# Hybrid attention and convolution transformer layer with modulation and gated FFN

A Trainium2 kernel in raw Bass, and a series of changes to it. Each change is traced through the code, then its result is given.

The sync engine streams tiles of 2048 columns through the `RAW` = 6 slots of `raw`, each slot with its own `raw_ready` semaphore. Every tile except the `ada` ones is split in two: the scalar engine writes the high part to `w_hi`, the vector engine writes the remainder to `w_lo`, and both buffers rotate through `PARTS` = 3 slots. Activations are split likewise into `act_hi` and `act_lo`, and the tensor engine's `product` sums three matmuls per product in PSUM. `pair` computes a `conv` tile as two column blocks `c` of eight steps `k`. Hand-placed semaphores order all engines: `hi_done` and `lo_done` announce split weights, `w_used` frees a weight slot, and the `xn_` counts announce the normalised input.

## The inputs

The reference program's inputs, by name, type and shape:

~~~text
x: float32 [1, 256, 1024]
c: float32 [1, 1024]
rel_bias: float32 [8, 32]
ada_w: float32 [1, 1024, 6144]
ada_b: float32 [1, 6144]
norm1_g: float32 [1, 1024]
w_in: float32 [1, 1024, 2560]
q_norm_g: float32 [1, 64]
k_norm_g: float32 [1, 64]
conv_dw_w: float32 [1, 31, 512]
conv_dw_b: float32 [1, 512]
conv_norm_g: float32 [1, 512]
conv_norm_b: float32 [1, 512]
w_out: float32 [1, 1024, 1024]
norm2_g: float32 [1, 1024]
w_up: float32 [1, 1024, 5632]
ffn_dw_w: float32 [1, 3, 5632]
ffn_dw_b: float32 [1, 5632]
w_down: float32 [1, 2816, 1024]
~~~

## The kernel

This version passes the check below. Parts that the changes do not touch are left out, as marked.

~~~python
import math
from contextlib import ExitStack
import numpy as np
import concourse.bass as bass
from concourse import mybir
D_MODEL, SEQ = 1024, 256
HEADS, HEAD_DIM = 8, 64
CONV_TAPS, FFN_TAPS = 31, 3
FFN_HIDDEN = 2816
N_BUCKETS, MAX_DISTANCE = 32, 1024
EPS, NEG = 1e-6, -1e30
P = 128
KT = D_MODEL // P
ST = SEQ // P
CT = D_MODEL // 2 // P
FT = FFN_HIDDEN // P
SLOT = 2048
HALF = SLOT // 2
ADA_GROUPS = [(0, 1, 2, 3), (4, 5, 10, 11), (6, 7, 8, 9)]
UP_DOWN = [("up", 0), ("up", 1)]
for _i in range(FT // 2):
    if _i + 1 < FT // 2:
        UP_DOWN += [("up", 2 * _i + 2), ("up", 2 * _i + 3)]
    UP_DOWN += [("down", _i)]
ADA_AFTER = {("conv", 1): 1, ("conv", 2): 1, ("conv", 3): 1, ("qk", 0): 1, ("qk", 1): 1, ("qk", 2): 1, ("qk", 3): 2}
ADA_AT_HEAD = (2, 2, 1)
STREAM = [("ada", k) for k in range(KT)] + [("conv", 0)]
_ada = KT
for _s in [("conv", j) for j in range(1, CT)] + [("qk", j) for j in range(CT)] + [("v", 0), ("v", 1)]:
    STREAM.append(_s)
    for _ in range(ADA_AFTER.get(_s, 0)):
        STREAM.append(("ada", _ada))
        _ada += 1
ADA_LATE = range(_ada, 3 * KT)
STREAM += [("ada", n) for n in ADA_LATE] + [("out", j) for j in range(4)] + UP_DOWN
OUT_TILES = [0, 1, 4, 5, 6, 7, 2, 3]
SPLIT = [x for x in STREAM if x[0] != "ada"]
AT = {x: n for n, x in enumerate(STREAM)}
SP_AT = {x: m for m, x in enumerate(SPLIT)}
RAW, PARTS = 6, 3
COLS = {}
# ... lines 42 to 47 left out
N_COLS = _at
LEAD = 20
TAPS = [(1, i) for i in range(LEAD)]
TAPS += [(t, i - LEAD * (t == 3)) for i in range(LEAD, CONV_TAPS) for t in (1, 3)]
TAPS += [(3, i) for i in range(CONV_TAPS - LEAD, CONV_TAPS)]
PAIR_TAPS = (TAPS.index((1, CONV_TAPS - 1)) + 1, len(TAPS))
MULTS = [(t, i) for t in (0, 2) for i in range(CONV_TAPS)]
MULTS_PER_STEP = 7
def bucket_ranges():
    d = np.arange(SEQ)
    exact = N_BUCKETS // 2
    nf = np.maximum(d, 1).astype(np.float32)
    large = exact + (np.log(nf / np.float32(exact)) / np.float32(math.log(MAX_DISTANCE / exact))
                     * np.float32(N_BUCKETS - exact)).astype(np.int32)
    b = np.where(d < exact, d, np.minimum(large, N_BUCKETS - 1))
    return [(int(v), int(d[b == v][0]), int(d[b == v][-1])) for v in np.unique(b)]
def hymba_layer(nc, stream, x_t, x_rows, cols_in, ada_b_gates, rel_bias, out):
    f32, f32r = mybir.dt.float32, mybir.dt.float32r
    ALU, ACT = mybir.AluOpType, mybir.ActivationFunctionType
    toeplitz_rows = nc.dram_tensor("toeplitz_rows", [HEADS, 384], f32, kind="Internal").ap()
    ctx = ExitStack()
    with ctx:
        def sb(name, shape, dt=f32):
            return ctx.enter_context(nc.sbuf_tensor(name, shape, dt))
        def sem(name):
            return ctx.enter_context(nc.semaphore(name))
        bank = [ctx.enter_context(nc.psum_tensor(f"bank{i}", [P, 512], f32)) for i in range(8)]
# ... lines 75 to 112 left out
        prob = sb("prob", [P, 3, 384])
        prob_t = sb("prob_t", [P, 2, 384])
        peak = sb("peak", [P, 2 * HEADS])
        npeak = sb("npeak", [P, 2 * HEADS])
        total = sb("total", [P, 2 * HEADS])
        rtotal = sb("rtotal", [P, 2 * HEADS])
        ssq2 = sb("ssq2", [P, 2 * ST])
        half2 = sb("half2", [P, ST])
        diag = sb("diag", [P, ST, P])
        rms2 = sb("rms2", [P, ST])
        rinv2 = sb("rinv2", [P, ST])
        tmp = qk
        ug = bias[:, 0:4, :].rearrange("p (t g) s -> p t g s", t=2)
        silu_g = bias[:, 4:6, :]
        hid = bias[:, 6:8, :]
        hid_hi = sb("hid_hi", [P, 4, SEQ], f32r)
        hid_lo = sb("hid_lo", [P, 4, SEQ], f32r)
        eps = sb("eps", [P, 1])
        raw_ready = [sem(f"raw_ready{i}") for i in range(RAW)]
        cols_ready, xt_ready, xr_ready = sem("cols_ready"), sem("xt_ready"), sem("xr_ready")
        gates_b_ready, table_ready = sem("gates_b_ready"), sem("table_ready")
        rows_stored, bias_ready = sem("rows_stored"), sem("bias_ready")
        half_ready, half_hi, half_lo = sem("half_ready"), sem("half_hi"), sem("half_lo")
        pool_step, consts_ready = sem("pool_step"), sem("consts_ready")
        ada_used, w_used = sem("ada_used"), sem("w_used")
        hi_done, lo_done = sem("hi_done"), sem("lo_done")
        silu_c_ready, xsq_ready, ssq_ready, rms_ready = (sem(s) for s in ("silu_c_ready", "xsq_ready", "ssq_ready", "rms_ready"))
        mod_done, mod_rows_ready, mod_cols_ready = sem("mod_done"), sem("mod_rows_ready"), sem("mod_cols_ready")
        mod_cols_read = sem("mod_cols_read")
        gate_bc, gate_ready, gate2_ready = sem("gate_bc"), sem("gate_ready"), sem("gate2_ready")
        xn_full, xn_hi, xn_lo, xn_lo_pool = (sem(s) for s in ("xn_full", "xn_hi", "xn_lo", "xn_lo_pool"))
        sig_ready, glu_ready = sem("sig_ready"), sem("glu_ready")
        tap, tap_mult, pool_tap = sem("tap"), sem("tap_mult"), sem("pool_tap")
        qk_raw, qk_sq_ready, qk_ssq, qk_std, qk_inverted, qk_turned, qk_rs, qk_bc, qk_normed = (
            sem(s) for s in ("qk_raw", "qk_sq_ready", "qk_ssq", "qk_std", "qk_inverted", "qk_turned", "qk_rs", "qk_bc", "qk_normed"))
        v_ready, rinv_ready, xhat_ready, mixed = sem("v_ready"), sem("rinv_ready"), sem("xhat_ready"), sem("mixed")
        scores, biased, peaked, exped, inverted, normed, turned, turned_copied, attended, att_hi, att_lo = (
            sem(s) for s in ("scores", "biased", "peaked", "exped", "inverted", "normed", "turned", "turned_copied",
                             "attended", "att_hi", "att_lo"))
        gn_mean, gn_centred, gn_sq, gn_ssq, gn_std, gn_inverted, gn_turned, gn_rs, gn_bc, gn_scaled, gn_silu, mix_hi, mix_lo = (
            sem(s) for s in ("gn_mean", "gn_centred", "gn_sq", "gn_ssq", "gn_std", "gn_inverted", "gn_turned", "gn_rs", "gn_bc", "gn_scaled",
                             "gn_silu", "mix_hi", "mix_lo"))
        x2_part, x2_left, x2_right, x2_sq, x2_half, x2_std, x2_rs, x2_diag, x2_turned, xn2_full, xn2_hi, xn2_lo, xn2_lo_pool = (
            sem(s) for s in ("x2_part", "x2_left", "x2_right", "x2_sq", "x2_half", "x2_std", "x2_rs", "x2_diag", "x2_turned",
                             "xn2_full", "xn2_hi", "xn2_lo", "xn2_lo_pool"))
        tap2, tap1, tap0, gated, hidden, hid_hi_ready, hid_lo_ready, down_done = (
            sem(s) for s in ("tap2", "tap1", "tap0", "gated", "hidden", "hid_hi_ready", "hid_lo_ready", "down_done"))
        out_part, out_ready, stored = sem("out_part"), sem("out_ready"), sem("stored")
        def col(name, i=0):
            a, _ = COLS[name]
            return cols[:, a + i:a + i + 1]
        def cols_of(name):
            a, n = COLS[name]
            return cols[:, a:a + n]
        def slot(kind, i):
            return raw[:, AT[kind, i] % RAW, :]
        def arrived(eng, kind, i):
            n = AT[kind, i]
            eng.wait_ge(raw_ready[n % RAW], 16 * (n // RAW + 1))
        def parts(m):
            return w_hi[:, m % PARTS, :], w_lo[:, m % PARTS, :]
        def tap_prod(n):
            return xmod[:, n % KT, :]
        POOL_LOWS = 3
        ROWS = [(0, P, P), (P, 384, 0)]
        GN_BANK = (6, 5)
        OUT_BANK = 4
        HIGH_AT_HEAD = {0: SP_AT["out", 0], 2: SP_AT["out", 1], 4: SP_AT["out", 2], 5: SP_AT["out", 3], 6: SP_AT["up", 0]}
        LOW_AT_HEAD = {1: SP_AT["out", 0], 4: SP_AT["out", 1], 5: SP_AT["out", 2], 6: SP_AT["out", 3], 7: SP_AT["up", 0]}
        block = ctx.enter_context(nc.Block())
        @block.sync
        def _(sp):
            sp.dma_start(cols[:, :], cols_in).then_inc(cols_ready, 16)
            for n, (kind, i) in enumerate(STREAM):
                if n >= RAW:
                    k0, i0 = STREAM[n - RAW]
                    if k0 == "ada":
                        sp.wait_ge(ada_used, i0 + 1)
                    else:
                        sp.wait_ge(lo_done, SP_AT[k0, i0] + 1)
                if (kind, i) == ("conv", 0):
                    sp.dma_start(raw[:, n % RAW, 0:HALF], stream[n, :, 0:HALF]).then_inc(half_ready, 16)
                    sp.dma_start(raw[:, n % RAW, HALF:], stream[n, :, HALF:]).then_inc(raw_ready[n % RAW], 16)
                else:
                    sp.dma_start(raw[:, n % RAW, :], stream[n]).then_inc(raw_ready[n % RAW], 16)
                if n == 0:
                    sp.dma_start(xt[:, :, :], x_t).then_inc(xt_ready, 16)
                if (kind, i) == ("v", 1):
                    sp.wait_ge(rows_stored, 16)
                    sp.dma_start(bias[:, :, :], bass.AP(toeplitz_rows.tensor, 0, [[1, P], [384, HEADS], [1, SEQ]])
                                 ).then_inc(bias_ready, 16)
                if (kind, i) == ("qk", 3):
                    sp.dma_start(gates_b[:, :], ada_b_gates).then_inc(gates_b_ready, 16)
                if (kind, i) == ("up", 0):
                    sp.dma_start(xr[:, :, :], x_rows).then_inc(xr_ready, 16)
            for t in range(ST):
                for n in range(2):
                    sp.wait_ge(out_ready, 2 * t + n + 1)
                    sp.dma_start(out[t, :, n * 512:(n + 1) * 512], xmod[:, 4 * t + 2 * n:4 * t + 2 * n + 2, :].rearrange("p a b -> p (a b)")).then_inc(stored, 16)
            sp.wait_ge(stored, 16 * 2 * ST)
        @block.gpsimd
        def _(pool):
            step = [0]
            def chained(ins):
                step[0] += 1
                ins.then_inc(pool_step, 1)
                pool.wait_ge(pool_step, step[0])
# ... lines 220 to 245 left out
            for k in range(POOL_LOWS):
                pool.wait_ge(xn_full, k + 1)
                pool.wait_ge(xn_hi, k + 1)
                nc.gpsimd.tensor_tensor(act_lo[:, k, :], xmod[:, k, :], act_hi[:, k, :].bitcast(f32),
                                        ALU.subtract).then_inc(xn_lo_pool, 1)
            added = 0
            for n, (j, i) in enumerate(MULTS):
# ... lines 253 to 255 left out
                if i >= 2:
                    pool.wait_ge(pool_tap, added)
                nc.gpsimd.tensor_tensor(conv[:, j, :], conv[:, j, :], tap_prod(n), ALU.add).then_inc(pool_tap, 1)
                added += 1
            for g in range(2):
# ... lines 261 to 263 left out
                nc.gpsimd.tensor_tensor(xmod[:, 2 * g:2 * g + 2, :], conv[:, 2 * g:2 * g + 2, :],
                                        conv[:, 2 * g:2 * g + 2, :], ALU.mult).then_inc(gn_sq, 1)
            pool.wait_ge(xr_ready, 16)
            for t in range(ST):
                pool.wait_ge(x2_part, 2 * t + 1)
                nc.gpsimd.tensor_tensor(xr[:, t, 0:512], xr[:, t, 0:512], tmp[:, 2 * t, :], ALU.add).then_inc(x2_left, 1)
            for k in range(1, KT, 2):
                pool.wait_ge(xn2_hi, k + 1)
                nc.gpsimd.tensor_tensor(act_lo[:, k, :], xt[:, k, :], act_hi[:, k, :].bitcast(f32),
                                        ALU.subtract).then_inc(xn2_lo_pool, 1)
        @block.scalar
        def _(act):
            def split_hi(m):
                if m >= len(SPLIT):
                    return
                arrived(act, *SPLIT[m])
                if m >= PARTS:
                    act.wait_ge(w_used, m - PARTS + 1)
                nc.scalar.activation(w_hi[:, m % PARTS, :], slot(*SPLIT[m]), ACT.Copy).then_inc(hi_done, 1)
            act.wait_ge(cols_ready, 16)
            nc.scalar.activation(silu_c[:, :], cols_of("c"), ACT.Silu).then_inc(silu_c_ready, 1)
            act.wait_ge(xt_ready, 16)
            nc.scalar.activation(xmod[:, :, :], xt[:, :, :], ACT.Square).then_inc(xsq_ready, 1)
            act.wait_ge(consts_ready, 1)
            act.wait_ge(ssq_ready, 1)
            nc.scalar.activation(rms[:, :], bank[7][:, 0:SEQ], ACT.Sqrt, scale=1.0 / D_MODEL,
                                 bias=eps[:, :]).then_inc(rms_ready, 1)
            act.wait_ge(half_ready, 16)
            nc.scalar.activation(w_hi[:, 0, 0:HALF], slot(*SPLIT[0])[:, 0:HALF], ACT.Copy).then_inc(half_hi, 1)
            arrived(act, *SPLIT[0])
            nc.scalar.activation(w_hi[:, 0, HALF:], slot(*SPLIT[0])[:, HALF:], ACT.Copy).then_inc(hi_done, 1)
            act.wait_ge(xhat_ready, 1)
            act.wait_ge(mod_cols_read, 2)
            for k in range(KT):
                nc.scalar.activation(act_hi[:, k, :], xt[:, k, :], ACT.Identity, scale=scale[:, 0, k:k + 1],
                                     bias=shift[:, 0, k:k + 1]).then_inc(xn_hi, 1)
            split_hi(1)
            def conv_gate(j):
                act.wait_ge(w_used, SP_AT["conv", j] + 1)
                if j >= 2:
                    act.wait_ge(glu_ready, j - 1)
                nc.scalar.activation(glu_gate[:, j % 2, :], bank[j % 2][:, 0:SEQ], ACT.Sigmoid).then_inc(sig_ready, 1)
                sigs[0] += 1
            def qk_raw_out(j):
                act.wait_ge(w_used, SP_AT["qk", j] + 1)
                nc.scalar.activation(qk[:, j, :], bank[j % 2][:, :], ACT.Copy).then_inc(qk_raw, 1)
                if j >= 2:
                    act.wait_ge(qk_ssq, j - 1)
                nc.scalar.activation(qk_sq[:, j % 2, :], bank[j % 2][:, :], ACT.Square).then_inc(qk_sq_ready, 1)
# ... lines 313 to 323 left out
            def mults(count):
                for n in range(done_mults[0], min(done_mults[0] + count, len(MULTS))):
# ... lines 326 to 333 left out
                    else:
                        if n >= KT:
                            act.wait_ge(pool_tap, sum(k > 0 for _, k in MULTS[:n - KT + 1]))
                        nc.scalar.activation(tap_prod(n), glu[:, j, i:i + SEQ], ACT.Copy, scale=w).then_inc(tap_mult, 1)
                    done_mults[0] = n + 1
            for m in range(SP_AT["v", 1] + 1):
# ... lines 340 to 346 left out
            def exps(h):
                for t, (a, b, _) in enumerate(ROWS):
                    n = 2 * h + t
                    act.wait_ge(peaked, h + 1)
                    nc.scalar.activation(prob[:, h % 3, a:b], prob[:, h % 3, a:b], ACT.Exp, bias=npeak[:, n:n + 1],
                                         accum_out=total[:, n:n + 1]).then_inc(exped, 1)
            def turn_copy(h):
                act.wait_ge(turned, h + 1)
                if h >= 2:
                    act.wait_ge(attended, h - 1)
                nc.scalar.activation(prob_t[:, h % 2, :], bank[2][:, 0:384], ACT.Copy).then_inc(turned_copied, 1)
            def att_hi_part(j):
                act.wait_ge(attended, 2 * j + 2)
                nc.scalar.activation(act_hi[:, j, :], bank[3][:, 0:SEQ], ACT.Copy).then_inc(att_hi, 1)
            def gn_deviation():
                act.wait_ge(gn_ssq, 1)
                nc.scalar.activation(gn_stat[:, :], bank[6][:, 0:ST * 8], ACT.Sqrt, scale=1.0 / 64,
                                     bias=eps[:, :]).then_inc(gn_std, 1)
            def gn_swish():
                for j in range(CT):
                    act.wait_ge(gn_scaled, j + 1)
                    nc.scalar.activation(xmod[:, CT + j, :], conv[:, j, :], ACT.Silu, bias=col("gn_b", j)).then_inc(gn_silu, 1)
            nc.scalar.activation(half2[:, 0:1], eps[:, :], ACT.Exp)
            act.wait_ge(w_used, SP_AT["v", 1] + 1)
            for t in range(ST):
                nc.scalar.activation(v[:, t, :], bank[4 + t][:, :], ACT.Copy).then_inc(v_ready, 1)
            exps(0)
            for h in range(HEADS):
# ... lines 375 to 388 left out
            for i in range(2 * ST):
                act.wait_ge(x2_right if i % 2 else x2_left, i // 2 + 1)
                nc.scalar.activation(xmod[:, 2 * i:2 * i + 2, :].rearrange("p a b -> p (a b)"),
                                     xr[:, i // 2, (i % 2) * 512:(i % 2) * 512 + 512], ACT.Square,
                                     accum_out=ssq2[:, i:i + 1]).then_inc(x2_sq, 1)
                t = i // 2
                if i % 2 == 0:
                    act.wait_ge(x2_sq, i + 1)
                    nc.scalar.activation(half2[:, t:t + 1], ssq2[:, i:i + 1], ACT.Identity, scale=1.0 / D_MODEL,
                                         bias=eps[:, :]).then_inc(x2_half, 1)
                else:
                    act.wait_ge(x2_sq, i + 1)
                    act.wait_ge(x2_half, t + 1)
                    nc.scalar.activation(rms2[:, t:t + 1], ssq2[:, i:i + 1], ACT.Sqrt, scale=1.0 / D_MODEL,
                                         bias=half2[:, t:t + 1]).then_inc(x2_std, 1)
            for n in range(2):
                act.wait_ge(gate_bc, n + 3)
                nc.scalar.activation(gate[:, 1, n * 512:n * 512 + 512], bank[4 + n][:, :], ACT.Copy).then_inc(gate2_ready, 1)
            for k in range(KT):
                act.wait_ge(x2_turned, k - k % 2 + 2)
                nc.scalar.activation(xt[:, k, :], bank[k // 2][:, (k % 2) * SEQ:(k % 2) * SEQ + SEQ], ACT.Identity,
                                     scale=scale[:, 1, k:k + 1], bias=shift[:, 1, k:k + 1]).then_inc(xn2_full, 1)
            split_hi(SP_AT["up", 2])
            def tap_two(t):
                act.wait_ge(w_used, SP_AT["up", t] + 1)
                if t >= 2:
                    act.wait_ge(hidden, t - 1)
                for g in range(2):
                    nc.scalar.activation(ug[:, t % 2, g, :], bank[4 + 2 * (t % 2) + g][:, 0:SEQ], ACT.Identity,
                                         scale=col("ffn_w", (g * FT + t) * FFN_TAPS + 2),
                                         bias=col("ffn_b", g * FT + t)).then_inc(tap2, 1)
            def gate_silu(t):
                act.wait_ge(tap0, 2 * t + 2)
                nc.scalar.activation(silu_g[:, t % 2, :], ug[:, t % 2, 1, :], ACT.Silu).then_inc(gated, 1)
            def hid_high(t):
                act.wait_ge(hidden, t + 1)
                if t >= 4:
                    act.wait_ge(w_used, SP_AT["down", t // 2 - 2] + 1)
                nc.scalar.activation(hid_hi[:, t % 4, :], hid[:, t % 2, :], ACT.Copy).then_inc(hid_hi_ready, 1)
            m0 = SP_AT["up", 0]
            for m in range(m0, len(SPLIT)):
# ... lines 430 to 438 left out
        def _(dve):
            def split_lo(m):
                if m >= len(SPLIT):
                    return
                dve.wait_ge(hi_done, m + 1)
                arrived(dve, *SPLIT[m])
                if m >= PARTS:
                    dve.wait_ge(w_used, m - PARTS + 1)
                nc.vector.tensor_tensor(w_lo[:, m % PARTS, :], slot(*SPLIT[m]),
                                        w_hi[:, m % PARTS, :].bitcast(f32), ALU.subtract).then_inc(lo_done, 1)
            dve.wait_ge(rms_ready, 1)
            nc.vector.reciprocal(rinv[:, :], rms[:, :]).then_inc(rinv_ready, 1)
# ... lines 451 to 456 left out
            def xn_low(k):
                dve.wait_ge(xn_full, k + 1)
                dve.wait_ge(xn_hi, k + 1)
                nc.vector.tensor_tensor(act_lo[:, k, :], xmod[:, k, :], act_hi[:, k, :].bitcast(f32),
                                        ALU.subtract).then_inc(xn_lo, 1)
            def mod_rows_out(which):
                dve.wait_ge(mod_done, 1 + 2 * which)
                nc.vector.tensor_copy(mod_rows[:, :], bank[7 * which][:, :]).then_inc(mod_rows_ready, 1)
            def mod_columns(which, gain, shift_b, scale_b):
                dve.wait_ge(mod_cols_ready, which + 1)
                turned_rows = bank[1 if which == 0 else 4][:, :].rearrange("p (j q r) -> p q j r", j=4, q=4)
                nc.vector.tensor_tensor(shift[:, which, :].rearrange("p (q j) -> p q j", q=2), turned_rows[:, 0:2, :, 0],
                                        cols_of(shift_b).rearrange("p (q j) -> p q j", q=2), ALU.add)
                nc.vector.tensor_tensor(scale[:, which, :].rearrange("p (q j) -> p q j", q=2), turned_rows[:, 2:4, :, 0],
                                        cols_of(scale_b).rearrange("p (q j) -> p q j", q=2), ALU.add).then_inc(mod_cols_read, 1)
                dve.wait_ge(mod_cols_read, 2 * which + 1)
                nc.vector.scalar_tensor_tensor(scale[:, which, :], scale[:, which, :], 1.0, cols_of(gain), ALU.add,
                                               ALU.mult).then_inc(mod_cols_read, 1)
                dve.wait_ge(mod_cols_read, 2 * which + 2)
            mod_rows_out(0)
            dve.wait_ge(half_ready, 16)
            dve.wait_ge(half_hi, 1)
            nc.vector.tensor_tensor(w_lo[:, 0, 0:HALF], slot(*SPLIT[0])[:, 0:HALF],
                                    w_hi[:, 0, 0:HALF].bitcast(f32), ALU.subtract).then_inc(half_lo, 1)
            mod_columns(0, "norm1_g", "sh1_b", "sc1_b")
            dve.wait_ge(xhat_ready, 1)
            for k in range(KT):
                if k == POOL_LOWS:
                    arrived(dve, *SPLIT[0])
                    dve.wait_ge(hi_done, 1)
                    nc.vector.tensor_tensor(w_lo[:, 0, HALF:], slot(*SPLIT[0])[:, HALF:],
                                            w_hi[:, 0, HALF:].bitcast(f32), ALU.subtract).then_inc(lo_done, 1)
                nc.vector.tensor_scalar(xmod[:, k, :], xt[:, k, :], scale[:, 0, k:k + 1], shift[:, 0, k:k + 1],
                                        ALU.mult, ALU.add).then_inc(xn_full, 1)
                if k > POOL_LOWS:
                    xn_low(k - 1)
            xn_low(KT - 1)
            split_lo(1)
            done_taps, glus = [0], [0]
            def taps(n):
                for n_tap in range(done_taps[0], min(done_taps[0] + n, len(TAPS))):
                    j, i = TAPS[n_tap]
                    if glus[0] <= j:
                        return
                    w = col("conv_w", j * CONV_TAPS + i)
                    if i == 0:
                        dve.wait_ge(glu_ready, j + 1)
# ... lines 504 to 510 left out
            def after(m):
                kind, j = SPLIT[m]
                if kind == "conv":
                    dve.wait_ge(sig_ready, j + 1)
                    nc.vector.tensor_tensor(glu[:, j, CONV_TAPS - 1:], bank[j % 2][:, SEQ:2 * SEQ],
                                            glu_gate[:, j % 2, :], ALU.mult).then_inc(glu_ready, 1)
                    glus[0] += 1
# ... lines 518 to 525 left out
            def gn_centre(g):
                dve.wait_ge(gn_mean, g + 1)
                dve.wait_ge(tap, PAIR_TAPS[g])
                dve.wait_ge(pool_tap, (g + 1) * (CONV_TAPS - 1))
                both = conv[:, 2 * g:2 * g + 2, :].rearrange("p a b -> p (a b)")
                nc.vector.tensor_tensor(both, both, bank[GN_BANK[g]][:, :], ALU.subtract).then_inc(gn_centred, 1)
            def gn_scale():
                dve.wait_ge(gn_sq, 2)
                for j in range(CT):
                    dve.wait_ge(gn_bc, j // 2 + 1)
                    half = slice((j % 2) * SEQ, (j % 2) * SEQ + SEQ)
                    nc.vector.scalar_tensor_tensor(conv[:, j, :], conv[:, j, :], col("gn_g", j),
                                                   bank[GN_BANK[j // 2]][:, half], ALU.mult, ALU.mult).then_inc(gn_scaled, 1)
            def mix_parts():
                for j in range(CT):
                    dve.wait_ge(gn_silu, j + 1)
                    nc.vector.tensor_copy(act_hi[:, CT + j, :], xmod[:, CT + j, :]).then_inc(mix_hi, 1)
                for j in range(CT):
                    dve.wait_ge(mix_hi, j + 1)
                    nc.vector.tensor_tensor(act_lo[:, CT + j, :], xmod[:, CT + j, :], act_hi[:, CT + j, :].bitcast(f32),
                                            ALU.subtract).then_inc(mix_lo, 1)
            def qk_normalise(j):
                dve.wait_ge(qk_bc, j + 1)
                dve.wait_ge(qk_raw, j + 1)
                for part, gain in enumerate((q_gain[:, :], col("k_g"))):
                    cut = slice(part * SEQ, (part + 1) * SEQ)
                    nc.vector.scalar_tensor_tensor(qk[:, j, cut], qk[:, j, cut], gain, bank[j % 2][:, cut], ALU.mult,
                                                   ALU.mult).then_inc(qk_normed, 1)
# ... lines 554 to 586 left out
            def att_lo_part(j):
                dve.wait_ge(att_hi, j + 1)
                nc.vector.tensor_tensor(act_lo[:, j, :], bank[3][:, 0:SEQ], act_hi[:, j, :].bitcast(f32),
                                        ALU.subtract).then_inc(att_lo, 1)
            dve.wait_ge(bias_ready, 16)
            add_bias(0)
# ... lines 593 to 620 left out
            def x2_diagonal(t):
                dve.wait_ge(x2_std, t + 1)
                nc.vector.reciprocal(rinv2[:, t:t + 1], rms2[:, t:t + 1]).then_inc(x2_rs, 1)
                dve.wait_ge(x2_rs, t + 1)
                nc.vector.tensor_scalar(diag[:, t, :], ident[:, :], rinv2[:, t:t + 1], None, ALU.mult).then_inc(x2_diag, 1)
            def gated_mixer(i):
                half = slice((i % 2) * 512, (i % 2) * 512 + 512)
                dve.wait_ge(mixed, i + 1)
                nc.vector.tensor_tensor(tmp[:, i, :], bank[OUT_BANK + i][:, :], gate[:, 0, half], ALU.mult).then_inc(x2_part, 1)
            for t in range(ST):
                gated_mixer(2 * t)
                gated_mixer(2 * t + 1)
                dve.wait_ge(x2_part, 2 * t + 2)
                nc.vector.tensor_tensor(xr[:, t, 512:], xr[:, t, 512:], tmp[:, 2 * t + 1, :], ALU.add).then_inc(x2_right, 1)
            x2_diagonal(0)
            x2_diagonal(1)
            for k in range(KT):
                dve.wait_ge(xn2_full, k + 1)
                nc.vector.tensor_copy(act_hi[:, k, :], xt[:, k, :]).then_inc(xn2_hi, 1)
                if k % 2 == 1:
                    dve.wait_ge(xn2_hi, k)
                    nc.vector.tensor_tensor(act_lo[:, k - 1, :], xt[:, k - 1, :], act_hi[:, k - 1, :].bitcast(f32),
                                            ALU.subtract).then_inc(xn2_lo, 1)
            split_lo(SP_AT["up", 1])
            def earlier_taps(t):
# ... lines 646 to 655 left out
            def gate_hidden(t):
                dve.wait_ge(gated, t + 1)
                if t >= 2:
                    dve.wait_ge(hid_lo_ready, t - 1)
                nc.vector.tensor_tensor(hid[:, t % 2, :], ug[:, t % 2, 0, :], silu_g[:, t % 2, :],
                                        ALU.mult).then_inc(hidden, 1)
            def hid_low(t):
                dve.wait_ge(hid_hi_ready, t + 1)
                if t >= 4:
                    dve.wait_ge(w_used, SP_AT["down", t // 2 - 2] + 1)
                nc.vector.tensor_tensor(hid_lo[:, t % 4, :], hid[:, t % 2, :], hid_hi[:, t % 4, :].bitcast(f32),
                                        ALU.subtract).then_inc(hid_lo_ready, 1)
            m0 = SP_AT["up", 0]
            for m in range(m0, len(SPLIT)):
# ... lines 670 to 677 left out
            for t in range(ST):
                for n in range(2):
# ... lines 680 to 682 left out
                    if i >= 2:
                        dve.wait_ge(out_ready, i - 1)
                    nc.vector.tensor_tensor(tmp[:, i % 2, :], bank[i][:, :], gate[:, 1, cut], ALU.mult).then_inc(out_part, 1)
                    dve.wait_ge(out_part, i + 1)
                    nc.vector.tensor_tensor(xmod[:, 4 * t + 2 * n:4 * t + 2 * n + 2, :].rearrange("p a b -> p (a b)"),
                                            xr[:, t, cut], tmp[:, i % 2, :], ALU.add).then_inc(out_ready, 1)
        @block.tensor
        def _(pe):
            def product(o, stat, mov, first, last):
                (sh, sl), (mh, ml) = stat, mov
                nc.tensor.matmul(o, sh, mh, start=first, stop=False)
                nc.tensor.matmul(o, sh, ml, start=False, stop=False)
                return nc.tensor.matmul(o, sl, mh, start=False, stop=last)
            def weights(m, a, n):
                hi, lo = parts(m)
                return hi[:, a:a + n], lo[:, a:a + n]
            def acts(k, a, n):
                return act_hi[:, k, a:a + n], act_lo[:, k, a:a + n]
            def ready(m):
                pe.wait_ge(lo_done, m + 1)
                pe.wait_ge(hi_done, m + 1)
            def ada(n, to):
                arrived(pe, "ada", n)
                k = n % KT
                for q in range(4):
                    last = nc.tensor.matmul(bank[to][32 * q:32 * q + 32, :], silu_c[:, k:k + 1].to_broadcast([P, 32]),
                                            slot("ada", n)[:, 512 * q:512 * q + 512], start=(k == 0), stop=(k == KT - 1))
                last.then_inc(ada_used, 1)
            def ada_end(groups):
                pe.wait_ge(ada_used, groups * KT)
                nc.tensor.transpose(bank[(6, 7, 5)[groups - 1]][:, SEQ:SEQ + P], ident[:, :], ident[:, :]).then_inc(mod_done, 1)
            def turn_mod_rows(to):
                for j in range(4):
                    last = nc.tensor.transpose(bank[to][:, j * P:(j + 1) * P], mod_rows[:, j * P:(j + 1) * P], ident[:, :])
                last.then_inc(mod_cols_ready, 1)
            def keep_clock(n):
                for _ in range(n):
                    nc.tensor.transpose(bank[2][:, 0:P], ident[:, :], ident[:, :])
# ... lines 721 to 723 left out
                last = nc.tensor.matmul(bank[7][:, 0:SEQ], ones[:, :], xmod[:, k, :], start=(k == 0), stop=(k == KT - 1))
            last.then_inc(ssq_ready, 1)
            pe.wait_ge(silu_c_ready, 1)
            for k in range(KT):
                if k == KT - 1:
                    keep_clock(8)
                ada(k, 0)
            ada_end(1)
            keep_clock(4)
            pe.wait_ge(mod_rows_ready, 1)
            turn_mod_rows(1)
            keep_clock(14)
            def pair(m, to):
                for c in range(2):
                    for k in range(KT):
                        if m == 0 and c == 0 and k == 0:
                            pe.wait_ge(half_lo, 1)
                            pe.wait_ge(half_hi, 1)
                        elif m == 0 and c == 0 and k == KT // 2:
                            ready(0)
                        if m == 0 and c == 0:
                            pe.wait_ge(xn_hi, k + 1)
                            if k < POOL_LOWS:
                                pe.wait_ge(xn_lo_pool, k + 1)
                            else:
                                pe.wait_ge(xn_lo, k - POOL_LOWS + 1)
                        last = product(bank[to][:, c * SEQ:(c + 1) * SEQ], weights(m, k * 2 * P + c * P, P),
                                       acts(k, 0, SEQ), k == 0, k == KT - 1)
                last.then_inc(w_used, 1)
            ada_at = [KT]
            def later_ada(after):
                for _ in range(ADA_AFTER.get(after, 0)):
                    ada(ada_at[0], 2)
                    ada_at[0] += 1
            pe.wait_ge(mod_cols_read, 2)
            for j in range(CT):
                m = SP_AT["conv", j]
                if j > 0:
                    ready(m)
                if j >= 2:
                    pe.wait_ge(glu_ready, j - 1)
                pair(m, j % 2)
                later_ada(("conv", j))
            def qk_squares(j):
                pe.wait_ge(qk_sq_ready, j + 1)
                for t in range(ST):
                    for part in range(2):
                        a = t * 16 + part * 8 + 2 * j
                        last = nc.tensor.matmul(bank[6][:, a:a + 2],
                                                qk_sq[:, j % 2, part * SEQ + t * P:part * SEQ + (t + 1) * P],
                                                to_group[:, 0, 0:2], start=True, stop=True)
                last.then_inc(qk_ssq, 1)
            def qk_turn():
                pe.wait_ge(qk_inverted, 1)
                for t in range(ST):
                    last = nc.tensor.transpose(bank[6][0:16, SEQ + t * P:SEQ + (t + 1) * P],
                                               qk_inv[:, t * 16:(t + 1) * 16], ident[:, :])
                last.then_inc(qk_turned, 1)
# ... lines 782 to 802 left out
            def gn_means(g):
                pe.wait_ge(tap, PAIR_TAPS[g])
                pe.wait_ge(pool_tap, (g + 1) * (CONV_TAPS - 1))
                for c in range(2):
                    last = nc.tensor.matmul(bank[GN_BANK[g]][:, c * SEQ:(c + 1) * SEQ], half_mean[:, :],
                                            conv[:, 2 * g + c, :], start=True, stop=True)
                last.then_inc(gn_mean, 1)
            def gn_squares():
                for c in range(CT):
                    pe.wait_ge(gn_sq, c // 2 + 1)
                    for t in range(ST):
                        a = t * 8 + 2 * c
                        last = nc.tensor.matmul(bank[6][:, a:a + 2], xmod[:, c, t * P:(t + 1) * P],
                                                to_group[:, 0, 0:2], start=True, stop=True)
                last.then_inc(gn_ssq, 1)
            def gn_turn():
                pe.wait_ge(gn_inverted, 1)
                for t in range(ST):
                    last = nc.tensor.transpose(bank[6][0:8, SEQ + t * P:SEQ + (t + 1) * P], gn_inv[:, t * 8:(t + 1) * 8],
                                               ident[:, :])
                last.then_inc(gn_turned, 1)
            def gn_spread():
                pe.wait_ge(gn_rs, 1)
                for c in range(CT):
                    last = nc.tensor.matmul(bank[GN_BANK[c // 2]][:, (c % 2) * SEQ:(c % 2) * SEQ + SEQ],
                                            from_group[0:8, c, :], gn_rstd[:, :], start=True, stop=True)
                    if c % 2 == 1:
                        last.then_inc(gn_bc, 1)
            def v_half(i, t):
                m = SP_AT["v", i]
                ready(m)
                for k in range(KT // 2):
                    kk = i * KT // 2 + k
                    last = product(bank[4 + t][:, :], acts(kk, t * P, P), weights(m, k * 512, 512),
                                   kk == 0, kk == KT - 1)
                return last
            def late_ada(n):
                for _ in range(n):
                    ada(ada_at[0], 2 if ada_at[0] < 2 * KT else 7)
                    ada_at[0] += 1
                    if ada_at[0] == 2 * KT:
                        ada_end(2)
# ... lines 845 to 858 left out
            def head_scores(h):
                j, r = h // 2, slice(64 * (h % 2), 64 * (h % 2) + 64)
                pe.wait_ge(qk_normed, max(2 * (j + 1), 2 * CT if h < 2 else 0))
                if h >= 2:
                    pe.wait_ge(biased, 2 * (h - 1))
                for t, (a, b, _) in enumerate(ROWS):
                    last = nc.tensor.matmul(bank[h % 2][:, a:b], qk[r, j, t * P:(t + 1) * P], qk[r, j, SEQ:SEQ + b - a],
                                            start=True, stop=True)
                last.then_inc(scores, 1)
            def head_turn(h):
                pe.wait_ge(normed, h + 1)
                if h >= 1:
                    pe.wait_ge(turned_copied, h)
                for t in range(3):
                    last = nc.tensor.transpose(bank[2][:, t * P:(t + 1) * P], prob[:, h % 3, t * P:(t + 1) * P],
                                               ident[:, :])
                last.then_inc(turned, 1)
# ... lines 876 to 884 left out
            def spread_gate(n):
                nc.tensor.matmul(bank[4 if n < 2 else 2 + n][:, :], ones[32 * n:32 * n + 1, :],
                                 gates_b[32 * n:32 * n + 1, :], start=True, stop=True,
                                 tile_position=(32 * n, 0)).then_inc(gate_bc, 1)
            def out_part(i, banks=range(2 * ST)):
                m, k = SP_AT["out", i // 2], OUT_TILES[i]
                ready(m)
# ... lines 892 to 905 left out
            for h in range(HEADS):
# ... lines 907 to 925 left out
                elif h == 5:
                    out_part(1).then_inc(w_used, 1)
                    out_part(2)
                elif h == 6:
                    out_part(3).then_inc(w_used, 1)
                    out_part(4)
                else:
                    out_part(5).then_inc(w_used, 1)
                if h < len(ADA_AT_HEAD):
                    late_ada(ADA_AT_HEAD[h])
# ... lines 936 to 945 left out
            for n in range(2):
                pe.wait_ge(x2_part, n + 1)
                spread_gate(2 + n)
            pe.wait_ge(biased, 2 * HEADS)
            pe.wait_ge(att_lo, CT)
            for t in range(ST):
                pe.wait_ge(x2_diag, t + 1)
                pe.wait_ge(x2_left, t + 1)
                pe.wait_ge(x2_right, t + 1)
                for k in range(KT):
                    last = nc.tensor.matmul(bank[k // 2][:, (k % 2) * SEQ + t * P:(k % 2) * SEQ + (t + 1) * P],
# ... lines 957 to 994 left out
def _layout(x, c, rel_bias, ada_w, ada_b, norm1_g, w_in, q_norm_g, k_norm_g, conv_dw_w, conv_dw_b, conv_norm_g,
            conv_norm_b, w_out, norm2_g, w_up, ffn_dw_w, ffn_dw_b, w_down):
    a = {k: np.asarray(v) for k, v in locals().items()}
    def by_tile(v):
        return v.reshape(-1, P).T
    def pairs(w, first, second, n):
        w = w.reshape(KT, P, -1, P)
        return [np.stack([w[:, :, first + j], w[:, :, second + j]], 2).transpose(1, 0, 2, 3).reshape(P, SLOT)
                for j in range(n)]
# ... lines 1004 to 1026 left out
    parts = {
# ... lines 1028 to 1033 left out
        "q_g": np.tile(a["q_norm_g"][0], 2)[:, None], "k_g": np.tile(a["k_norm_g"][0], 2)[:, None],
# ... lines 1035 to 1045 left out
def kernel(**inputs):
# ... lines 1047 to 1050 left out
    for name, a in _layout(**inputs).items():
        a = np.ascontiguousarray(a)
        arrays[f"in_{name}"] = a
        args.append(nc.dram_tensor(f"in_{name}", a.shape, mybir.dt.from_np(a.dtype), kind="ExternalInput").ap())
    out = nc.dram_tensor("out_0", (ST, P, D_MODEL), mybir.dt.float32, kind="ExternalOutput").ap()
# ... lines 1056 to 1059 left out
~~~

## The check

Each version is built for the chip and then run in the instruction-level simulator with its race detector on. The run must end, and the outputs must be finite and agree with the reference within bounds. A version can fail by a data race (a PSUM bank conflict among them), a semaphore race, a deadlock, NaN or inf, wrong values, a read of memory that it has not written, or a refusal by the build. The simulator fills memory that was never written with NaN and refuses most reads of bytes that still belong to an earlier tile.

## Change 1, to the kernel above

~~~diff
--- before.py
+++ after.py
@@ -736,11 +736,6 @@
             def pair(m, to):
                 for c in range(2):
                     for k in range(KT):
-                        if m == 0 and c == 0 and k == 0:
-                            pe.wait_ge(half_lo, 1)
-                            pe.wait_ge(half_hi, 1)
-                        elif m == 0 and c == 0 and k == KT // 2:
-                            ready(0)
                         if m == 0 and c == 0:
                             pe.wait_ge(xn_hi, k + 1)
                             if k < POOL_LOWS:
~~~

The change removes from `pair` the waits on `half_lo` and `half_hi` and the call `ready(0)`, all of which applied to the first weight tile. Two things are to be checked: whether `mod_cols_read`, `xn_hi` and `xn_lo_pool` order the first half of `w_hi` and `w_lo` slot 0 before the matmuls reading it, and whether `xn_hi` and `xn_lo` do so for the second half.

`pair` reads tile 0 from column `k * 2 * P + c * P`, so k = 0 to 3 stays in columns 0 to 1023, the first half. The vector engine still runs `dve.wait_ge(half_hi, 1)`, writes `w_lo[:, 0, 0:HALF]`, and then `mod_columns`: two adds, a wait for `mod_cols_read` 1, and the op that raises it to 2. That op is a vector instruction issued after the wait for `half_hi` and after the `w_lo` write, and its increment covers the earlier vector ops. A count of 2 therefore stands behind both first-half writes. The tensor engine waits for it before the loop, and the scalar engine does so before raising `xn_hi`, on which the pool's `xn_lo_pool` depends.

The second half is read from k = 4, where `xn_lo` must be 2. At k = 3 the vector engine waits for `hi_done` 1 and writes `w_lo[:, 0, HALF:]`. Two `tensor_scalar` ops, `xn_low(3)`, another `tensor_scalar` and `xn_low(4)` follow, and the last raises `xn_lo` to 2. Block c = 1 comes after all these waits, so both halves are ordered.

Verdict: it passes the check.

Result: the version passed the check.

## Change 2, to the kernel above

~~~diff
--- before.py
+++ after.py
@@ -758,8 +758,7 @@
             pe.wait_ge(mod_cols_read, 2)
             for j in range(CT):
                 m = SP_AT["conv", j]
-                if j > 0:
-                    ready(m)
+                ready(m)
                 if j >= 2:
                     pe.wait_ge(glu_ready, j - 1)
                 pair(m, j % 2)
~~~

The change makes the tensor engine call `ready(m)` before every `conv` tile, the first included, while `pair` keeps its own waits for that tile. Two things are to be checked: whether `lo_done` and `hi_done` can both reach 1 without any result of the first `pair`, and whether the waits inside `pair` on `half_lo`, `half_hi`, `xn_hi`, `xn_lo_pool` and `xn_lo` can still be met afterwards.

`SP_AT["conv", 0]` is 0, so the added call waits for `lo_done` 1 and `hi_done` 1. The scalar engine raises `hi_done` after its second-half copy, and the vector engine raises `lo_done` at `k == POOL_LOWS`, after `mod_columns(0, ...)`. The `mod_cols_ready` that this needs comes from `turn_mod_rows(1)`, ahead of the loop. The sole increment inside `pair` is `last.then_inc(w_used, 1)` after c = 1, and `pair` already called `ready(0)` at c = 0, k = 4, in front of it. The earlier call thus holds back only the products of c = 0, k = 0 to 3, whose completion no semaphore reports ahead of the `ready(0)` in `pair`, so no producer of the two counts can depend on them.

The waits left in `pair` are lower bounds on counts that only rise. `half_hi` and `half_lo` each get 1. The scalar loop raises `xn_hi` to 8, and the pool raises `xn_lo_pool` to 3. The vector engine calls `xn_low` for 3 to 6 inside its loop and for 7 behind it, giving the 5 that k = 7 asks for. These producers need `mod_cols_read`, `xhat_ready`, `xn_full` and `xn_hi`, none raised by `pair`, so every wait is met.

Verdict: it passes the check.

Result: the version passed the check.

## Change 3, on top of change 1

~~~diff
--- before.py
+++ after.py
@@ -15,7 +15,6 @@
 CT = D_MODEL // 2 // P
 FT = FFN_HIDDEN // P
 SLOT = 2048
-HALF = SLOT // 2
 ADA_GROUPS = [(0, 1, 2, 3), (4, 5, 10, 11), (6, 7, 8, 9)]
 UP_DOWN = [("up", 0), ("up", 1)]
 for _i in range(FT // 2):
@@ -132,7 +131,6 @@
         cols_ready, xt_ready, xr_ready = sem("cols_ready"), sem("xt_ready"), sem("xr_ready")
         gates_b_ready, table_ready = sem("gates_b_ready"), sem("table_ready")
         rows_stored, bias_ready = sem("rows_stored"), sem("bias_ready")
-        half_ready, half_hi, half_lo = sem("half_ready"), sem("half_hi"), sem("half_lo")
         pool_step, consts_ready = sem("pool_step"), sem("consts_ready")
         ada_used, w_used = sem("ada_used"), sem("w_used")
         hi_done, lo_done = sem("hi_done"), sem("lo_done")
@@ -190,11 +188,7 @@
                         sp.wait_ge(ada_used, i0 + 1)
                     else:
                         sp.wait_ge(lo_done, SP_AT[k0, i0] + 1)
-                if (kind, i) == ("conv", 0):
-                    sp.dma_start(raw[:, n % RAW, 0:HALF], stream[n, :, 0:HALF]).then_inc(half_ready, 16)
-                    sp.dma_start(raw[:, n % RAW, HALF:], stream[n, :, HALF:]).then_inc(raw_ready[n % RAW], 16)
-                else:
-                    sp.dma_start(raw[:, n % RAW, :], stream[n]).then_inc(raw_ready[n % RAW], 16)
+                sp.dma_start(raw[:, n % RAW, :], stream[n]).then_inc(raw_ready[n % RAW], 16)
                 if n == 0:
                     sp.dma_start(xt[:, :, :], x_t).then_inc(xt_ready, 16)
                 if (kind, i) == ("v", 1):
@@ -288,10 +282,7 @@
             act.wait_ge(ssq_ready, 1)
             nc.scalar.activation(rms[:, :], bank[7][:, 0:SEQ], ACT.Sqrt, scale=1.0 / D_MODEL,
                                  bias=eps[:, :]).then_inc(rms_ready, 1)
-            act.wait_ge(half_ready, 16)
-            nc.scalar.activation(w_hi[:, 0, 0:HALF], slot(*SPLIT[0])[:, 0:HALF], ACT.Copy).then_inc(half_hi, 1)
-            arrived(act, *SPLIT[0])
-            nc.scalar.activation(w_hi[:, 0, HALF:], slot(*SPLIT[0])[:, HALF:], ACT.Copy).then_inc(hi_done, 1)
+            split_hi(0)
             act.wait_ge(xhat_ready, 1)
             act.wait_ge(mod_cols_read, 2)
             for k in range(KT):
@@ -474,18 +465,11 @@
                                                ALU.mult).then_inc(mod_cols_read, 1)
                 dve.wait_ge(mod_cols_read, 2 * which + 2)
             mod_rows_out(0)
-            dve.wait_ge(half_ready, 16)
-            dve.wait_ge(half_hi, 1)
-            nc.vector.tensor_tensor(w_lo[:, 0, 0:HALF], slot(*SPLIT[0])[:, 0:HALF],
-                                    w_hi[:, 0, 0:HALF].bitcast(f32), ALU.subtract).then_inc(half_lo, 1)
             mod_columns(0, "norm1_g", "sh1_b", "sc1_b")
             dve.wait_ge(xhat_ready, 1)
             for k in range(KT):
                 if k == POOL_LOWS:
-                    arrived(dve, *SPLIT[0])
-                    dve.wait_ge(hi_done, 1)
-                    nc.vector.tensor_tensor(w_lo[:, 0, HALF:], slot(*SPLIT[0])[:, HALF:],
-                                            w_hi[:, 0, HALF:].bitcast(f32), ALU.subtract).then_inc(lo_done, 1)
+                    split_lo(0)
                 nc.vector.tensor_scalar(xmod[:, k, :], xt[:, k, :], scale[:, 0, k:k + 1], shift[:, 0, k:k + 1],
                                         ALU.mult, ALU.add).then_inc(xn_full, 1)
                 if k > POOL_LOWS:
@@ -753,8 +737,7 @@
             pe.wait_ge(mod_cols_read, 2)
             for j in range(CT):
                 m = SP_AT["conv", j]
-                if j > 0:
-                    ready(m)
+                ready(m)
                 if j >= 2:
                     pe.wait_ge(glu_ready, j - 1)
                 pair(m, j % 2)
~~~

The change loads and splits the first `conv` tile whole, through `split_hi(0)` and `split_lo(0)`, drops `HALF` and the `half_` semaphores, and calls `ready(m)` for every `conv` tile. Two things are to be checked: whether `ready(0)` orders both whole-tile writes of `w_hi` and `w_lo` before `pair` without a cyclic wait, and whether `raw_ready`, `hi_done` and `lo_done` keep the counts their waiters expect.

`split_hi(0)` writes all 2048 columns of `w_hi` slot 0 and raises `hi_done` to 1. `split_lo(0)` waits for that count, writes all of `w_lo` slot 0 and raises `lo_done` to 1. Both skip the `w_used` wait because 0 is below `PARTS`. `ready(0)` waits for both counts before `pair` issues a matmul, so the two writes are complete. The tile's load waits for `ada_used` 3, and `mod_columns(0, ...)` for `mod_cols_ready` 1; the tensor engine raises both ahead of the loop. As for `xhat_ready`, `pair` at k = 0 already waits for `xn_hi` 1, which the scalar engine raises only after `act.wait_ge(xhat_ready, 1)`, so that semaphore rises without any matmul of `pair`. No circle closes.

`AT["conv", 0]` is 8, slot 2, so `arrived` asks for 32. Stream entry 2 gives 16 and the single load of entry 8 gives 16 more. `hi_done` and `lo_done` each gain one for tile 0, as every later `m + 1` assumes. Entry 14 refills slot 2 after `lo_done` 1, which now follows the whole read. Every printed wait on a `half_` semaphore goes together with its increment.

Verdict: it passes the check.

Result: the version passed the check.
